# A change to a kernel

A Trainium2 kernel in raw Bass. Each change is traced through the code before it is run; then its result is given, and at the end why.

## The inputs

From the reference program:

~~~python
D_MODEL = 1024
BATCH = 1
SEQ = 256
DEPTH = 2
GRID_W = 64
CTX_LEN = 256
ROPE_THETA = 10000.0
NORM_EPS = 1e-6
SUBLN_EPS = 1e-5
LN_EPS = 1e-5
Q_BLOCK = 128
A_GROUPS = 8
A_WIDTH = D_MODEL // 2
A_GROUP_DIM = A_WIDTH // A_GROUPS
A_CHUNK = 128
B_HEADS = 4
B_HEAD_DIM = 64
B_V_DIM = 2 * B_HEAD_DIM
B_WIDTH = B_HEADS * B_V_DIM
B_QK = B_HEADS * 2 * B_HEAD_DIM
EVEN_IN = 3 * A_WIDTH + 2 * B_QK + 2 * B_WIDTH
EVEN_MIX = A_WIDTH + B_WIDTH
EVEN_SPLITS = (A_WIDTH, 2 * A_WIDTH, 3 * A_WIDTH, 3 * A_WIDTH + B_QK,
               3 * A_WIDTH + 2 * B_QK, 3 * A_WIDTH + 2 * B_QK + B_WIDTH)
C_HEADS = 8
C_NOPE = 128
C_ROPE = 64
C_V = 128
C_Q_RANK = 256
C_KV_RANK = 128
C_WIDTH = C_HEADS * C_V
ODD_IN = C_Q_RANK + C_KV_RANK + C_ROPE + C_WIDTH
ODD_SPLITS = (C_Q_RANK, C_Q_RANK + C_KV_RANK, C_Q_RANK + C_KV_RANK + C_ROPE)
N_EVEN = (DEPTH + 1) // 2
N_ODD = DEPTH // 2
F32 = jnp.float32
HEAD_DIM = 64
HEADS_A = 8
HEADS_B = 8
HEADS_C = 8
WIDTH = HEADS_A * HEAD_DIM
def setup_inputs(seed=0):
    out = dict(first_inputs(seed))
    for name, value in second_inputs(seed + 1).items():
        if name != "x":
            out[name + "_2"] = value
    return out
def setup_inputs(seed=0):
    import zlib
    import numpy as np
    out = dict(_drawn_inputs(seed))
    spreads = {}
    factors = {'norm_w': 8.0,
     'ada_b': 5.768,
     'a_bs': 8.0,
     'a_ln_w': 8.0,
     'a_ln_b': 8.0,
     'b_lq1': 8.0,
     'b_lk1': 4.053,
     'b_lq2': 189.136,
     'b_lk2': 8.0,
     'b_subln_w': 8.0,
     'c_q_norm_w': 8.0,
     'c_wq_b': 2.697,
     'c_kv_norm_w': 8.0,
     'final_w': 2.702,
     'norm_gain_2': 4.118,
     'forget_bias_2': 2.866}
    for name, (base, spread) in spreads.items():
        noise = np.random.default_rng([zlib.crc32(name.encode()), seed]).standard_normal(out[name].shape)
        drawn = base * np.exp(spread * noise) if base else spread * noise
        out[name] = __import__('jax').numpy.asarray(drawn.astype(out[name].dtype))
    for name, factor in factors.items():
        out[name] = (out[name] * factor).astype(out[name].dtype)
    return out
~~~

## The kernel

This version passes the check below. Parts that the changes do not touch are left out, as marked.

~~~python
from contextlib import ExitStack
import numpy as np
import concourse.bass as bass
import concourse.mybir as mybir
F32 = mybir.dt.float32
F32R = mybir.dt.float32r
I32 = mybir.dt.int32
ALU = mybir.AluOpType
ACT = mybir.ActivationFunctionType
AX_X = mybir.AxisListType.X
P = 128
D = 1024
KT = D // P
SEQ = 256
TOK = 512
LAT, CTX = slice(0, SEQ), slice(SEQ, TOK)
# ... lines 17 to 39 left out
NRAW, NSPLIT, NBANK = 4, 3, 3
# ... lines 41 to 44 left out
CAUSAL, FORGET, SELECT = 0, 2, 1
BRANCH_ORDER = (CAUSAL, FORGET, SELECT)
NTRIP = 12
def constants():
# ... lines 49 to 65 left out
    two = lambda a: np.concatenate([a, a], axis=0)
# ... lines 67 to 94 left out
def chunk_groups(name, i):
# ... lines 96 to 100 left out
    if name == "wkv":
        keys = [("kn", 4 * i + j, "dve" if 4 * i + j in DVE_KEYS else "act") for j in range(4)]
# ... lines 103 to 114 left out
DVE_KEYS = (4, 5)
# ... lines 116 to 159 left out
L0_IN, L0_DRAIN = 28, 2
# ... lines 161 to 218 left out
def turns_block1():
    out = [(-1, ("vec", 0))] + [(-1, ("x", k)) for k in range(KT)]
    for s in range(L0_IN + L0_DRAIN):
# ... lines 222 to 304 left out
def build_program(nc, t, out):
    with ExitStack() as ctx:
# ... lines 307 to 314 left out
        m_hi, m_lo = sb("m_hi", [P, KT * TOK], F32R), sb("m_lo", [P, KT * TOK], F32R)
        cond32 = sb("cond32", [P, KT, 32])
        x_t = sb("x_t", [P, KT, TOK])
        h_hi, h_lo = sb("h_hi", [P, KT, TOK], F32R), sb("h_lo", [P, KT, TOK], F32R)
# ... lines 319 to 327 left out
        scr = sb("scr", [P, 2, TOK])
        tanh = sb("tanh", [P, 2, TOK])
        expd = sb("expd", [P, 2, TOK])
        prob = sb("prob", [P, 2, TOK])
        prob_t = sb("prob_t", [P, 2, TOK])
# ... lines 333 to 338 left out
        rs = sb("rs", [P, TOK])
        col = sb("col", [P, 4, 4])
        gain2_0 = sb("gain2_0", [P, KT])
        small = sb("small", [P, 64])
# ... lines 343 to 354 left out
        q_e = work[:, 6144:8192].rearrange("p (h n) -> p h n", h=4)
        k_e = work[:, 8192:10240].rearrange("p (h n) -> p h n", h=4)
        v_e = work[:, 10240:12288].rearrange("p (n c) -> p n c", n=4)
        gate_b = (q_e[:, 0, :], k_e[:, 0, :], q_e[:, 1, :], k_e[:, 1, :])
        x_tok = work[:, 6144:10240].rearrange("p (n c) -> p n c", n=4)
        ws_raw = prob[:, :, :].rearrange("p a (g q) -> p (a g) q", q=P)
        ws_t = expd[:, :, :].rearrange("p a (g q) -> p (a g) q", q=P)
# ... lines 362 to 368 left out
        ckv_o, cq_o = expd[:, 0, :], expd[:, 1, :].rearrange("p (k n) -> p k n", k=2)
# ... lines 370 to 384 left out
        soft = [neg_s[:, 0, :], neg_s[:, 1, :], expd[:, 0, 0:384], expd[:, 1, 0:384]]
# ... lines 386 to 395 left out
        few_rows = slice(HEAD_DIM, N_SMALL)
        misc_sb = rope[few_rows, 1, :]
        qi_h, ki_h = x_t[:, 0:4, CTX], x_t[:, 4, CTX]
# ... lines 399 to 408 left out
        y_squares = small[:, 40:44]
        pj, sc, tr, ac = ps("pj", [P, NBANK, 512]), ps("sc", [P, 2, 512]), ps("tr", [P, 2, 512]), ps("ac", [P, 512])
# ... lines 411 to 438 left out
        sc_done, max_set, exp_set, prob_set = sem("sc_done"), sem("max_set"), sem("exp_set"), sem("prob_set")
        pv_done, o_set = sem("pv_done"), sem("o_set")
        hs_sq, hs_sum, hs_scaled = sem("hs_sq"), sem("hs_sum"), sem("hs_scaled")
        subln = small[:, 56:57]
# ... lines 443 to 447 left out
        ctx_bank = [sc[:, 1, 0:SEQ], tr[:, 0, 0:SEQ], tr[:, 1, 0:SEQ]]
        ctx_sums, ctx_rows = ac[:, 2:4], sc[:, 1, CTX]
# ... lines 450 to 459 left out
        mg_set, mg_lo = sem("mg_set"), sem("mg_lo")
        x_turned, x_copied, gain_in, out_used = sem("x_turned"), sem("x_copied"), sem("gain_in"), sem("out_used")
        y_sq, y_gained, y_act, y_dve = sem("y_sq"), sem("y_gained"), sem("y_act"), sem("y_dve")
        last_mean, last_root, last_set = sem("last_mean"), sem("last_root"), sem("last_set")
        block = ctx.enter_context(nc.Block())
        def bank(g):
            return pj[:, g % NBANK, :]
        def value_bank(name, n):
            return (bank(n) if name == "av" else (sc[:, 0, :], sc[:, 1, :], ac[:, :])[n]) if n < 3 else tr[:, 1, :]
# ... lines 469 to 474 stand in the diff
            return slice(cols.start + P * n, cols.start + P * n + P)
        def merge_turned(lay, half, n):
            use = TB + lay * NT2 + TR2_OF[("mt", (half, n))]
            tiles = (slice(None), slice(4 * half, 4 * half + 4), token_tile(EARLY[lay], n))
            return use, tr[:, use % 2, :].rearrange("p (m q) -> p m q", m=4), h_hi[tiles], h_lo[tiles]
        def y_group(half, n):
            return G2_OF[("out", 2 * half + n)]
        def y_cols(half):
            return slice(512 * half, 512 * half + 512)
# ... lines 484 to 502 left out
        def ada_bank(n):
            if n >= ADA_FIRST:
                return bank(G1_OF[("ada", n)]), bank(G1_OF[("adat", n)])
            place = (sc[:, 1, :], ac[:, :])[n % 2]
# ... lines 507 to 527 left out
        def weights_used(eng, r):
# ... lines 529 to 535 left out
            elif L0_IN + HALVED <= before < L0_IN + KT:
                eng.wait_ge(ctx_done, before - L0_IN - HALVED + 1)
            elif before >= RB + LAST * C2 + B2_IN:
# ... lines 539 to 543 left out
            elif before >= RB and is_partial(*B2_CHUNKS[(before - RB) % C2]):
# ... lines 545 to 573 left out
        def _(sp):
# ... lines 575 to 584 left out
            def load_ada(n):
# ... lines 586 to 590 left out
                for half in range(2):
                    tiles = slice(4 * half, 4 * half + 4)
# ... lines 593 to 637 left out
        def _(act):
# ... lines 639 to 656 left out
            def norm_hi(u, k, cols, shift):
# ... lines 658 to 660 left out
                else:
                    nc.scalar.activation(h_hi[:, k, cols], ntmp[:, u % 4, :], ACT.Identity,
                                         bias=shift).then_inc(n_hi, 1)
# ... lines 664 to 666 left out
            def early_h_hi(lay, k):
                if k == 0 and lay == 0:
                    act.wait_ge(gain_set, 1)
                nc.scalar.activation(h_hi[:, k, EARLY[lay]], x_t[:, k, LAT], ACT.Copy, scale=layer_gain(lay, k))\
# ... lines 671 to 682 left out
            def modulated_hi(pair, part):
                if part == 0:
                    act.wait_ge(amod_set, 2 * pair + 2)
                for v in range(4 * pair + 2 * part, 4 * pair + 2 * part + 2):
                    k, half = norm_tile(0, v)
                    norm_hi(v, k, (LAT, CTX)[half], mod[:, 0, k, half:half + 1])
# ... lines 689 to 720 left out
            nc.scalar.activation(small[:, 60:61], ones[:, 0:1], ACT.Gelu)
            split_hi(HELD)
            def l0_turned(use):
# ... lines 724 to 727 left out
                elif kind == "p":
                    if i >= 2:
                        act.wait_ge(pv_done, i - 1)
                    nk = TOK if i % 4 < 2 else SEQ
                    turned(use, prob_t[:, i % 2, 0:nk], src[:, 0:nk])
                else:
# ... lines 734 to 737 left out
                    nc.scalar.activation(expd[:, i % 2, :], src, ACT.Copy, scale=subln).then_inc(tr_free, 1)
# ... lines 739 to 742 left out
            def l0_evacuate(c):
# ... lines 744 to 753 left out
                elif kind in ("bq", "bk"):
                    n = 2 * i + (kind == "bk")
                    scale = QK_SCALE if kind == "bq" else 1.0
                    dst = q_e if kind == "bq" else k_e
                    rope_input(n, scale, src[:, LAT])
                    nc.scalar.activation(dst[:, i, CTX], src[:, CTX], ACT.Copy, scale=scale).then_inc(freed["act"], 1)
                else:
                    n = i + 4 * (kind == "az")
                    if n >= 2:
                        prev = L0_CHUNKS[c - 2]
# ... lines 764 to 776 stand in the diff
                act.wait_ge(pr_set, n + 1)
                nc.scalar.activation(m_hi[:, TOK * i:TOK * i + TOK], prod_e[:, n % NMIX, :], ACT.Copy).then_inc(m_hi_set, 1)
            n_turn = TR1_OF[("ws", 0)]
            for s in range(L0_IN + L0_DRAIN):
                while TURNS1[n_turn][0] == s - 1 and TR1[n_turn][0] not in L1_TURNS:
                    l0_turned(n_turn)
                    n_turn += 1
                for u in L0_UNITS.get(s - 2, []):
                    act.wait_ge(pv_done, slot_units(L0_UNITS, u)[-1] + 1)
                    nc.scalar.activation(o_e[:, u // 4, P * (u % 4):P * (u % 4) + P], ac[:, P * (u % 4):P * (u % 4) + P],
# ... lines 787 to 797 left out
                if HELD < s <= L0_IN:
# ... lines 799 to 802 left out
                if s == LN_RSTD:
                    act.wait_ge(ln_stat, 4)
                    after(nc.scalar.activation(lnst[:, :, 0], lnst[:, :, 7], ACT.Ln, bias=eps_ln[:, 0:1]))
                    nc.scalar.activation(lnst[:, :, 1], lnst[:, :, 0], ACT.Exp, scale=-0.5).then_inc(ln_rstd, 1)
                units = L0_UNITS.get(s, [])
                if len(units) == 2:
                    l0_exp(units[0])
                if s in ADA_OF_SLOT:
                    ada_evacuate(ADA_OF_SLOT[s])
                if HELD - AHEAD < s < L0_IN:
                    split_hi(s + AHEAD)
                if s == LAM_SLOT:
                    act.wait_ge(lam_set, 2)
                    nc.scalar.activation(small[:, 34:36], small[:, 32:34], ACT.Exp).then_inc(lam_exp, 1)
                if units:
                    l0_exp(units[-1])
# ... lines 819 to 821 left out
            for m in range(KT + 1):
                if m >= 1:
                    cols = slice(0, TOK) if m <= HALVED else LAT
                    act.wait_ge(*freed_at(G1_OF[("eout", m - 1)], None))
                    square(1, m - 1, x_t[:, m - 1, cols], cols.stop).then_inc(sq_done, 1)
                if m <= HALVED:
                    split_hi(L0_IN + m + AHEAD)
            def context_square(m):
# ... lines 830 to 832 left out
                nc.scalar.activation(scr[:, m % 2, CTX], x_t[:, m, CTX], ACT.Square).then_inc(ctx_sq, 1)
# ... lines 834 to 838 left out
            def l1_norm_hi(v0, v1):
                for v in range(v0, v1):
                    k, half = norm_tile(1, v)
                    norm_hi(2 * KT + v, k, (LAT, CTX)[half], mod[:, 1, k, half:half + 1])
# ... lines 843 to 851 left out
            def l1_evacuate(c):
                for kind, i, engine in chunk_groups(*L1_CHUNKS[c]):
# ... lines 854 to 862 left out
                    elif kind == "cq":
                        nc.scalar.activation(scr[:, i, 0:SEQ], src[:, 0:SEQ], ACT.Square).then_inc(lat_sq, 1)
                        nc.scalar.activation(cq_o[:, i, :], src[:, 0:SEQ], ACT.Copy).then_inc(freed["act"], 1)
                    elif kind == "kr":
                        rope_input(8, 1.0, src[:, LAT])
                        nc.scalar.activation(kr_o[:, CTX], src[:, CTX], ACT.Copy).then_inc(freed["act"], 1)
                    elif kind == "cz":
# ... lines 870 to 872 left out
                    elif kind == "kn":
                        nc.scalar.activation(kn_o[:, i, :], src, ACT.Copy).then_inc(freed["act"], 1)
                    elif kind == "qn":
                        nc.scalar.activation(qn_o[:, i, :], src[:, 0:SEQ], ACT.Copy, scale=MLA_SCALE).then_inc(freed["act"], 1)
                    elif kind == "qr":
# ... lines 878 to 881 left out
            for s in range(L1_IN + L1_DRAIN):
# ... lines 883 to 888 left out
                if p is not None:
                    heads, q = slice(p // 2 * 2, p // 2 * 2 + 2), slice(P * (p % 2), P * (p % 2) + P)
# ... lines 891 to 910 left out
                if s in L1_PAIR:
                    for u in (2 * L1_PAIR[s], 2 * L1_PAIR[s] + 1):
                        act.wait_ge(max_set, 32 + u + 1)
                        act.wait_ge(prob_set, 16 + u - 1)
                        n = 32 + u
                        nc.scalar.activation(expd[:, u % 2, :], sc[:, u % 2, :], ACT.Exp, bias=small[:, n % 8:n % 8 + 1],
                                             accum_out=small[:, 8 + n % 8:9 + n % 8]).then_inc(exp_set, 1)
            for m in range(KT + 1):
                if 1 <= m < KT:
                    split_hi(C0 + L1_IN + m + AHEAD)
                if m >= 1:
                    act.wait_ge(*freed_at(G1_OF[("oout", m - 1)], None))
                    early_h_hi(0, m - 1)
                    square(2, m - 1, x_t[:, m - 1, LAT], SEQ)
                    nc.scalar.activation(scr[:, (m - 1) % 2, SEQ:TOK], x_t[:, m - 1, LAT], ACT.Square,
# ... lines 926 to 928 left out
            for lay in range(LAYERS_2):
                def h_evacuate(c):
                    for kind, i, _ in chunk_groups(*B2_CHUNKS[c]):
# ... lines 932 to 938 left out
                        elif kind in ("q", "k"):
# ... lines 940 to 945 left out
                        elif kind == "v":
# ... lines 947 to 950 left out
                        elif kind == "g":
# ... lines 952 to 956 left out
                        elif kind == "merge":
# ... lines 958 to 966 left out
                def h_turned(use):
# ... lines 968 to 972 left out
                    elif kind == "cf":
                        turned(at, decay_rest[0:N_DECAY, :], src[0:N_DECAY, 0:SEQ])
                    elif kind == "mt":
# ... lines 976 to 991 left out
                for s in range(B2_IN + B2_DRAIN):
                    if lay == LAST and s - 1 in RESIDUAL_SLOT:
                        n = RESIDUAL_SLOT[s - 1]
                        act.wait_ge(x_turned, n + 1)
                        nc.scalar.activation(y_tok[:, n % 2, y_cols(n // 2)], sc[:, n % 2, :], ACT.Copy).then_inc(x_copied, 1)
# ... lines 997 to 1014 left out
                    if s == LOG_SLOT:
                        act.wait_ge(fx_set, lay + 1)
                        after(nc.scalar.activation(lfa, lf, ACT.Abs))
                        after(nc.scalar.activation(lfa, lfa, ACT.Exp, scale=-1.0))
                        nc.scalar.activation(lfa, lfa, ACT.Ln, bias=ones[:, 0:1]).then_inc(fe_set, 1)
                        nc.scalar.activation(small[:, 61:62], ones[:, 0:1], ACT.Exp)
                    for k in NORM_SLOT.get(s, ()):
                        norm_hi(4 * KT + lay * KT + k, k, NORMED[lay], None)
                    if s in IDX_SLOT:
# ... lines 1024 to 1027 left out
                        for n in (2 * m, 2 * m + 1):
                            if n >= 2:
                                act.wait_ge(is_acc, lay * 16 + 2 * (n - 1))
                            nc.scalar.activation(relu[:, n % 2, :], sc[:, n % 2, 0:384], ACT.Relu).then_inc(is_relu, 1)
                    t = PAIR_SLOT.get(s)
                    if t is not None:
                        for u in (2 * t, 2 * t + 1):
                            for i, (a, b) in enumerate(((0, 128), (128, 384))):
                                act.wait_ge(neg_set, lay * 48 + 2 * u + i + 1)
                                j = 2 * (u % 4) + i
                                nc.scalar.activation(soft[u % 4][:, a:b], soft[u % 4][:, a:b], ACT.Exp, scale=-1.0,
                                                     bias=small[:, j:j + 1], accum_out=small[:, 8 + j:9 + j])\
                                    .then_inc(exp2_set, 1)
                    t = PAIR_SLOT.get(s - 1)
                    if t is not None:
                        for u in (2 * t, 2 * t + 1):
                            act.wait_ge(recip_set, lay * 24 + u + 1)
                            for i, (a, b) in enumerate(((0, 128), (128, 384))):
                                j = 16 + 2 * (u % 4) + i
                                nc.scalar.activation(soft[u % 4][:, a:b], soft[u % 4][:, a:b], ACT.Copy, scale=small[:, j:j + 1])\
                                    .then_inc(prob2_set, 1)
                for m in range(KT + 1 if lay < LAST else 0):
                    if 1 <= m < KT:
                        split_hi(pos(B2_IN + m, lay) + AHEAD)
                    if m >= 1:
                        act.wait_ge(*freed_at(G2_OF[("out", m - 1)], lay))
                        early_h_hi(lay + 1, m - 1)
                        square(3 + lay, m - 1, x_t[:, m - 1, LAT], SEQ).then_inc(sq_done, 1)
# ... lines 1056 to 1065 left out
            nc.scalar.activation(small[:, 61:62], ones[:, 0:1], ACT.Sqrt)
# ... lines 1067 to 1079 left out
        def _(dve):
# ... lines 1081 to 1138 left out
            def norm_tmp(u, k, cols, gain, spread):
                nc.vector.scalar_tensor_tensor(ntmp[:, u % 4, :], x_t[:, k, cols], gain, sc[:, 0, spread], ALU.mult,
# ... lines 1141 to 1167 left out
            def early_h_lo(lay, k):
                dve.wait_ge(early_hi, lay * KT + k + 1)
                nc.vector.scalar_tensor_tensor(h_lo[:, k, EARLY[lay]], x_t[:, k, LAT], layer_gain(lay, k),
# ... lines 1171 to 1183 left out
            def ada_finish(n):
# ... lines 1185 to 1188 left out
                bias = vec[:, col:col + 2].rearrange("p (e a) -> p e a", a=1).broadcast_to([P, 2, 2])
                signal = ada_set if n < ADA_FIRST else freed["dve"]
                parts = ada_bank(n)[1][:, 0:2 * P].rearrange("p (e c q) -> p e q c", e=2, c=4)[:, :, 0:2, :]
                after(nc.vector.tensor_reduce(mod[:, layer, m0:m0 + 2, :], parts, AX_X, ALU.add))
                nc.vector.tensor_tensor(mod[:, layer, m0:m0 + 2, :], mod[:, layer, m0:m0 + 2, :], bias, ALU.add)\
# ... lines 1194 to 1200 left out
            def modulated_norm(layer, v0, v1, chunk=None):
                dve.wait_ge(rs_set, layer + 1)
                for v in range(v0, v1 + 1):
                    u = 2 * KT * layer + v
                    if v < v1:
                        k, half = norm_tile(layer, v)
                        norm_tmp(u, k, (LAT, CTX)[half], amod[:, layer, half, k:k + 1], (LAT, CTX)[half])
                    if chunk is not None and v == v0 + 1:
                        split_lo(chunk)
                    if v > v0:
                        k, half = norm_tile(layer, v - 1)
                        norm_lo(u - 1, k, (LAT, CTX)[half], mod[:, layer, k, half:half + 1])
# ... lines 1213 to 1222 left out
            neg_lam = small[:, 36:37]
# ... lines 1224 to 1234 left out
            def l0_evacuate(c):
# ... lines 1236 to 1238 left out
                g = G1_OF[(kind, i)]
                if kind in ("bq", "bk"):
                    n = 2 * i + (kind == "bk")
                    dve.wait_ge(rope_in, n + 1)
                    rotate(rope[:, n % 2, :], (q_e if kind == "bq" else k_e)[:, i, LAT], ax_cos, ax_sin, AX_SHUFFLE)
                elif kind == "az":
                    dst = product_place(i)
                    silu_times_2(g, 4 + i, dst, TOK)
                    nc.vector.scalar_tensor_tensor(dst, dst, 0.5, gate_e[:, i, :], ALU.mult, ALU.mult).then_inc(pr_set, 1)
# ... lines 1248 to 1258 stand in the diff
                j = 2 * u % 8
                r0, r1 = small[:, 16 + j:17 + j], small[:, 17 + j:18 + j]
                dve.wait_ge(exp_set, 2 * u + 2)
                dve.wait_ge(tr_done, TR1_OF[("p", u - 2)] + 1 if u >= 2 else TR1_OF[("ws", 1)] + 1)
                after(nc.vector.reciprocal(small[:, 16 + j:18 + j], small[:, 8 + j:10 + j]))
                after(nc.vector.tensor_tensor(r1, r1, neg_lam, ALU.mult))
                dst = prob[:, u % 2, 0:nk]
                after(nc.vector.tensor_scalar(dst, expd[:, 0, 0:nk], r0, None, ALU.mult))
                nc.vector.scalar_tensor_tensor(dst, expd[:, 1, 0:nk], r1, dst, ALU.mult, ALU.add).then_inc(prob_set, 1)
            def product_lo(i):
                n = MIX_ORDER.index(i)
                dve.wait_ge(m_hi_set, n + 1)
                cols = slice(TOK * i, TOK * i + TOK)
                nc.vector.tensor_tensor(m_lo[:, cols], prod_e[:, n % NMIX, :], m_hi[:, cols].bitcast(F32), ALU.subtract)\
                    .then_inc(m_lo_set, 1)
            def head_sum(h):
                dve.wait_ge(hs_sq, h + 1)
                squares = scr[:, h % 2, :].rearrange("p (i d) -> p i d", i=4)
                nc.vector.tensor_reduce(lnst[:, 3, 4 * (h % 2):4 * (h % 2) + 4], squares, AX_X, ALU.add).then_inc(hs_sum, 1)
# ... lines 1278 to 1286 left out
            def head_end(h):
                dve.wait_ge(tr_free, TR1_OF[("ht", h)] + 1)
                nc.vector.tensor_tensor(product_place(4 + h), expd[:, h % 2, :], gate_b[h], ALU.mult).then_inc(pr_set, 1)
            for s in range(L0_IN + L0_DRAIN):
                if s == LAM_SLOT:
                    dve.wait_ge(lam_in, 16 * (4 + LAYERS_2))
                    for j in range(2):
                        nc.vector.tensor_tensor_reduce(lamt[:, 2 * j, :], lamt[:, 2 * j, :], lamt[:, 2 * j + 1, :], 1.0, 0.0,
                                                       ALU.mult, ALU.add, small[:, 32 + j:33 + j]).then_inc(lam_set, 1)
                if s == LAM_SLOT + 1:
                    dve.wait_ge(lam_exp, 1)
                    after(nc.vector.tensor_tensor(neg_lam, small[:, 35:36], small[:, 34:35], ALU.subtract))
# ... lines 1299 to 1319 left out
                if s in (MIX_SLOT, MIX_SLOT + 1):
                    for m in range(2 * (s - MIX_SLOT), 2 * (s - MIX_SLOT) + 2):
                        dve.wait_ge(sc_mix, m + 1)
                        biased = prod_e[:, m % 2, :]
                        bias = bias_s[:, P * m:P * m + P].rearrange("p (a q) -> p a q", a=1).broadcast_to([P, 4, P])
                        nc.vector.tensor_tensor(biased.rearrange("p (n q) -> p n q", n=4),
                                                sc[:, m % 2, :].rearrange("p (n q) -> p n q", n=4), bias, ALU.add)\
# ... lines 1327 to 1329 left out
                units = L0_UNITS.get(s, [])
                if units:
                    l0_max(units[0])
                if 1 <= s <= L0_IN:
# ... lines 1334 to 1339 left out
                if len(units) == 2:
                    l0_normalise(units[0])
                    l0_max(units[1])
                if HELD - AHEAD < s < L0_IN:
                    split_lo(s + AHEAD)
                if units:
                    l0_normalise(units[-1])
# ... lines 1347 to 1352 left out
            for m in range(KT + 1):
                if m >= 1:
                    g = G1_OF[("eout", m - 1)]
                    proj_ready(dve, g, None)
                    last = nc.vector.scalar_tensor_tensor(x_t[:, m - 1, LAT], bank(g)[:, LAT], mod[:, 0, 2 * KT + m - 1, 0:1],
                                                          x_t[:, m - 1, LAT], ALU.mult, ALU.add)
                    if m <= HALVED:
                        last = nc.vector.scalar_tensor_tensor(x_t[:, m - 1, CTX], bank(g)[:, CTX],
                                                              mod[:, 0, 2 * KT + m - 1, 1:2], x_t[:, m - 1, CTX], ALU.mult, ALU.add)
                    last.then_inc(freed["dve"], 1)
                if m >= 2:
                    add_square(1, m - 2, TOK if m - 2 < HALVED else SEQ)
                if m <= HALVED:
                    split_lo(L0_IN + m + AHEAD)
            norm_rsqrt(1, 2)
            def context_residual(m):
                dve.wait_ge(ctx_done, m - HALVED + 1)
                nc.vector.scalar_tensor_tensor(x_t[:, m, CTX], ctx_bank[m - HALVED], mod[:, 0, 2 * KT + m, 1:2],
                                               x_t[:, m, CTX], ALU.mult, ALU.add).then_inc(ctx_res, 1)
            def l1_tmp(v):
                k, half = norm_tile(1, v)
                cols, rows = ((LAT, sc[:, 0, LAT]), (CTX, ctx_rows))[half]
                u = 2 * KT + v
                nc.vector.scalar_tensor_tensor(ntmp[:, u % 4, :], x_t[:, k, cols], amod[:, 1, half, k:k + 1], rows,
                                               ALU.mult, ALU.mult).then_inc(n_tmp, 1)
            def l1_lo(v):
                k, half = norm_tile(1, v)
                norm_lo(2 * KT + v, k, (LAT, CTX)[half], mod[:, 1, k, half:half + 1])
# ... lines 1381 to 1408 left out
            def l1_evacuate(c):
                for kind, i, _ in chunk_groups(*L1_CHUNKS[c]):
                    g = G1_OF[(kind, i)]
                    if kind == "kr":
                        dve.wait_ge(rope_in, 9)
                        rotate(rope[:, 0, :], kr_o[:, LAT], ax_cos, ax_sin, AX_SHUFFLE)
                    elif kind == "qr":
                        dve.wait_ge(*freed_at(g, None))
                        rotate(rope[:, (9 + i) % 2, :], qr_o[:, i, :], ax_cos, ax_sin, AX_SHUFFLE)
                    elif kind == "cz":
                        silu_times_2(g, 8 + i, x_t[:, i, CTX], SEQ)
                    elif kind == "vm":
# ... lines 1421 to 1428 left out
            for s in range(L1_IN + L1_DRAIN):
                if s == LAT_SLOT + 1:
                    dve.wait_ge(lat_rs, 2)
                    nc.vector.scalar_tensor_tensor(ntmp[:, 0:2, :].rearrange("p a n -> p (a n)"), ckv_o,
                                                   vec[:, V_KVN:V_KVN + 1], sc[:, 0, :], ALU.mult, ALU.mult).then_inc(lat_tmp, 1)
# ... lines 1434 to 1446 left out
                if s == LAT_SLOT:
                    dve.wait_ge(lat_rs, 1)
                    for k in range(2):
                        nc.vector.scalar_tensor_tensor(ntmp[:, 2 + k, :], cq_o[:, k, :], vec[:, V_QN + k:V_QN + k + 1],
                                                       sc[:, 1, LAT], ALU.mult, ALU.mult).then_inc(lat_tmp, 1)
# ... lines 1452 to 1455 left out
                if p is not None:
                    heads, q = slice(p // 2 * 2, p // 2 * 2 + 2), slice(P * (p % 2), P * (p % 2) + P)
# ... lines 1458 to 1462 left out
                if s in L1_PAIR:
                    dve.wait_ge(sc_done, 32 + L1_PAIR[s] + 1)
                    for u in (2 * L1_PAIR[s], 2 * L1_PAIR[s] + 1):
                        n = 32 + u
                        nc.vector.tensor_reduce(small[:, n % 8:n % 8 + 1], sc[:, u % 2, :], AX_X, ALU.max, negate=True)\
                            .then_inc(max_set, 1)
# ... lines 1469 to 1472 left out
                if p is not None:
                    heads, q = slice(p // 2 * 2, p // 2 * 2 + 2), slice(P * (p % 2), P * (p % 2) + P)
# ... lines 1475 to 1478 left out
                if s in L1_PAIR:
                    for u in (2 * L1_PAIR[s], 2 * L1_PAIR[s] + 1):
# ... lines 1481 to 1484 left out
                        after(nc.vector.reciprocal(small[:, 16 + j:17 + j], small[:, 8 + j:9 + j]))
                        nc.vector.tensor_scalar(prob[:, u % 2, :], expd[:, u % 2, :], small[:, 16 + j:17 + j], None, ALU.mult)\
# ... lines 1487 to 1493 left out
            for m in range(KT + 1):
                if m >= 1:
                    g = G1_OF[("oout", m - 1)]
                    proj_ready(dve, g, None)
                    nc.vector.scalar_tensor_tensor(x_t[:, m - 1, LAT], bank(g)[:, LAT], mod[:, 1, 2 * KT + m - 1, 0:1],
                                                   x_t[:, m - 1, LAT], ALU.mult, ALU.add).then_inc(freed["dve"], 1)
                if m >= 2:
                    add_square(2, m - 2, TOK)
# ... lines 1502 to 1507 left out
            add_square(2, KT - 1, TOK)
            two_norms_rsqrt(2, 2)
            tile_cols = ((0, 128), (128, 384))
            for lay in range(LAYERS_2):
                masks = (mask[:, P:SEQ], mask)
                def h_evacuate(c):
                    for kind, i, _ in chunk_groups(*B2_CHUNKS[c]):
# ... lines 1515 to 1518 left out
                        elif kind == "g":
# ... lines 1520 to 1527 left out
                        elif kind == "y":
# ... lines 1529 to 1565 left out
                def head_scores(u):
# ... lines 1567 to 1571 left out
                    for i, (a, b) in enumerate(tile_cols):
                        bias = sel[:, a:b] if branch == SELECT else masks[i]
                        col = 2 * (u % 4) + i
                        nc.vector.tensor_tensor_reduce(soft[u % 4][:, a:b], bank_s[:, u % 2, a:b], bias, -1.0, 3e38, ALU.add,
                                                       ALU.min, small[:, col:col + 1]).then_inc(neg_set, 1)
                def head_reciprocal(u):
                    j = 2 * (u % 4)
                    dve.wait_ge(exp2_set, lay * 48 + 2 * u + 2)
                    nc.vector.reciprocal(small[:, 16 + j:18 + j], small[:, 8 + j:10 + j]).then_inc(recip_set, 1)
# ... lines 1581 to 1584 left out
                def h_norm(k0, k1):
                    for k in range(k0, k1):
                        u = 4 * KT + lay * KT + k
                        if k < KT:
                            nc.vector.scalar_tensor_tensor(ntmp[:, u % 4, :], x_t[:, k, LAT], layer_gain(lay, k),
                                                           sc[:, 0, factor], ALU.mult, ALU.mult).then_inc(n_tmp, 1)
# ... lines 1591 to 1593 left out
                for s in range(B2_IN + B2_DRAIN):
# ... lines 1595 to 1603 left out
                    if s == 3:
                        h_norm(6, KT + 1)
                        if lay == 0:
                            nc.vector.tensor_scalar(rs[:, 0:SEQ], sc[:, 0, 0:SEQ], 1.0, None, ALU.mult).then_inc(x_set, 1)
# ... lines 1608 to 1731 left out
        def _(pe):
# ... lines 1733 to 1740 left out
            def chunk_terms(kind, i, c, lay):
                wh, wl = split_views(pos(c, lay))
                kt = wh.shape[1]
                if kind in ("au", "bq", "bk", "az", "bz", "ckv", "kr"):
                    return [(wh[:, k, :], wl[:, k, :], h_hi[:, k, :], h_lo[:, k, :]) for k in range(kt)], TOK
                if kind in ("cq", "cz"):
                    return [(wh[:, k, :], wl[:, k, :], h_hi[:, k, LAT], h_lo[:, k, LAT]) for k in range(kt)], SEQ
                if kind in ("q", "k", "g"):
                    return [(wh[:, k, :], wl[:, k, :], h_hi[:, k, NORMED[lay]], h_lo[:, k, NORMED[lay]]) for k in range(kt)], SEQ
                if kind == "eout":
                    return [(wh[:, k, :], wl[:, k, :], m_hi[:, TOK * k:TOK * k + TOK], m_lo[:, TOK * k:TOK * k + TOK])
                            for k in range(kt)], TOK
# ... lines 1753 to 1755 left out
                if kind == "kn":
                    a = slice(P * (i % 4), P * (i % 4) + P)
                    return [(wh[:, 0, a], wl[:, 0, a], kvn_hi, kvn_lo)], TOK
                if kind == "vm":
                    a = slice(P * i[1], P * i[1] + P)
                    return [(kvn_hi[:, a], kvn_lo[:, a], wh[:, 0, TOK:2 * TOK], wl[:, 0, TOK:2 * TOK])], TOK
                if kind == "qn":
                    a = slice(P * (i % 2), P * (i % 2) + P)
                    return [(wh[:, k, a], wl[:, k, a], cqn_hi[:, k, :], cqn_lo[:, k, :]) for k in range(kt)], SEQ
                if kind == "qr":
                    a = slice(2 * P, 3 * P)
# ... lines 1767 to 1787 left out
            def project_tokens(c, lay):
# ... lines 1789 to 1795 left out
                for n in range(2):
# ... lines 1797 to 1799 left out
                    for e in range(2):
                        k = 2 * j + e
                        if kind == "branch":
                            rows = g_hi[:, 4 * b + k, P * n:P * n + P], g_lo[:, 4 * b + k, P * n:P * n + P]
                        else:
                            tok = token_tile(NORMED[lay], n)
                            rows = h_hi[:, k, tok], h_lo[:, k, tok]
                        last = products(bank(g), (*rows, wh[:, e, :], wl[:, e, :]), k == 0, k == kt - 1)
# ... lines 1808 to 1811 left out
            def condition(n):
                if n >= ADA_FIRST:
                    group_bank_free(pe, G1_OF[("ada", n)], None)
                elif n >= 2:
# ... lines 1816 to 1840 left out
            def spread(s, nt):
                pe.wait_ge(col_set, s + 1)
                for i in range(nt):
                    last = nc.tensor.matmul(sc[:, 0, P * i:P * i + P], col[:, 2, i:i + 1].broadcast_to([P, P]), ident,
# ... lines 1845 to 1852 left out
            def value_part(name, j, e, tiles=range(4)):
# ... lines 1854 to 1857 left out
                for n in tiles:
                    tok = slice(P * n, P * n + P)
# ... lines 1860 to 1867 left out
                    elif e == 1 and n == 3:
# ... lines 1869 to 1901 left out
            def l0_scores(u):
                h, i = u // 4, u % 4
                keys = slice(0, TOK) if i < 2 else CTX
                if i == 0:
                    pe.wait_ge(rope_out, 2 * h + 2)
                    pe.wait_ge(*freed_at(G1_OF[("bk", h)], None))
                for a in range(2):
                    if u == 0:
                        pe.wait_ge(sc_mixed, 4)
# ... lines 1911 to 1918 stand in the diff
                for j in range(nk // P):
                    last = nc.tensor.transpose(tr[:, use % 2, P * j:P * j + P], src[:, P * j:P * j + P], ident)
                last.then_inc(tr_done, 1)
            def l0_turn_probs(u):
                turn_probs(TR1_OF[("p", u)], (prob_set, u + 1), prob[:, u % 2, :], TOK if u % 4 < 2 else SEQ)
            def l0_values(u):
                h, i = u // 4, u % 4
                tiles = range(4) if i < 2 else range(2, 4)
                pe.wait_ge(tr_free, TR1_OF[("p", u)] + 1)
# ... lines 1928 to 1941 left out
            for s in range(L0_IN + L0_DRAIN):
                units = L0_UNITS.get(s, [])
                if s in (MIX_SLOT, MIX_SLOT + 1):
# ... lines 1945 to 1948 left out
                    for m in range(2 * (s - MIX_SLOT), 2 * (s - MIX_SLOT) + 2):
                        if m >= 2:
                            pe.wait_ge(sc_mixed, m - 1)
                        for n in range(4):
                            for e in range(2):
                                g = 2 * m + e
                                last = nc.tensor.matmul(sc[64 * e:64 * e + 64, m % 2, P * n:P * n + P],
                                                        vt_e[:, n, 64 * g:64 * g + 64], ws_t[:, g, :], start=True, stop=True)
                        last.then_inc(sc_mix, 1)
                if units:
                    l0_scores(units[0])
                if s in ADA_OF_SLOT:
                    condition(ADA_OF_SLOT[s])
                for u in L0_UNITS.get(s - 1, []):
                    l0_turn_probs(u)
                if s in HEAD_TURN:
# ... lines 1965 to 1971 stand in the diff
                elif s in VALUE_CHUNKS and s >= HELD:
                    for e in range(2):
                        value_part(*L0_CHUNKS[s], e)
                elif HELD <= s < L0_IN:
                    project(s)
                if s in ADA_OF_SLOT:
                    condition_turn(ADA_OF_SLOT[s])
                for u in L0_UNITS.get(s - 1, []):
                    l0_values(u)
# ... lines 1981 to 1990 left out
            for m, part in ((0, (0.0, early)), (1, (0.0, early)), (0, (early, 1.0)), (1, (early, 1.0))):
                project(L0_IN + m, part=part, moving=ready, order=MIX_ORDER)
            for m in range(2, HALVED):
                project(L0_IN + m, order=MIX_ORDER)
            def half_project(m, cols, dst):
                wh, wl = split_views(pos(L0_IN + m, None))
                for n, k in enumerate(MIX_ORDER):
                    a = slice(TOK * k + cols.start, TOK * k + cols.stop)
                    last = products(dst, (wh[:, k, :], wl[:, k, :], m_hi[:, a], m_lo[:, a]), n == 0, n == KT - 1)
                return last
            for m in range(HALVED, KT):
                g = G1_OF[("eout", m)]
                pe.wait_ge(lo_done, L0_IN + m + 1)
                group_bank_free(pe, g, None)
                half_project(m, LAT, bank(g)[:, LAT]).then_inc(proj_done, 1)
            pe.wait_ge(tr_free, TR1_OF[("p1", 0)])
            for m in range(HALVED, KT):
                half_project(m, CTX, ctx_bank[m - HALVED]).then_inc(ctx_done, 1)
                if m == HALVED:
                    sum_squares(1, 2)
                elif m == HALVED + 1:
# ... lines 2012 to 2018 left out
            def l1_scores(p):
                hp, q = p // 2, slice(P * (p % 2), P * (p % 2) + P)
# ... lines 2021 to 2025 left out
                for e in range(2):
                    nc.tensor.matmul(sc[:, e, :], qn_o[:, 2 * hp + e, q], kn_o[:, 2 * hp + e, :], start=True, stop=False)
                for e in range(2):
                    rows = slice(64 * e, 64 * e + 64)
                    last = nc.tensor.matmul(sc[:, e, :], qr_o[rows, hp, q], kr_o[rows, :], start=False, stop=True)
                last.then_inc(sc_done, 1)
# ... lines 2032 to 2042 left out
            def l1_turn(p):
                for u in (2 * p, 2 * p + 1):
                    turn_probs(TR1_OF[("p1", u)], (prob_set, 16 + u + 1), prob[:, u % 2, :], TOK)
# ... lines 2046 to 2054 left out
            for s in range(L1_IN):
# ... lines 2056 to 2059 left out
                if s < L1_IN:
# ... lines 2061 to 2064 left out
                    elif name == "wkv":
                        ready = (lat_lo, lambda k: 2)
                    elif name == "wq":
# ... lines 2068 to 2072 left out
                    elif s == LAT_SLOT:
                        project(C0 + s, part=(0.0, 0.25))
                        latent_spread(sc[:, 1, :], q_stat, 2, 1)
# ... lines 2076 to 2081 left out
                        latent_spread(sc[:, 0, :], kv_stat, 4, 2)
                        project(C0 + s, part=(0.875, 1.0))
                    elif s == 2:
# ... lines 2085 to 2091 left out
                    elif s == 3:
# ... lines 2093 to 2099 left out
                    elif s >= 2:
# ... lines 2101 to 2119 left out
            for lay in range(LAYERS_2):
# ... lines 2121 to 2126 left out
                HALVES = (slice(0, 64), slice(64, 128))
                def index_scores(m):
                    pe.wait_ge(rope_out, ROPES1 + lay * ROPES2 + ROPE_ORDER.index(("qi", m // 2)) + 1)
                    pe.wait_ge(neg_set, lay * 48 + 4 * (m + 1))
                    for e, rows in enumerate(HALVES):
                        nc.tensor.matmul(sc[:, e, 0:128], qi_h[rows, m, 0:P], ki_h[rows, 0:P], start=True, stop=True)
                    for e, rows in enumerate(HALVES):
                        last = nc.tensor.matmul(sc[:, e, 128:384], qi_h[rows, m, P:SEQ], ki_h[rows, :], start=True, stop=True)
                    last.then_inc(is_done, 1)
                def duo_scores(n):
                    forget, decay = BRANCH_ORDER[n // 2] == FORGET, decays[lay]
                    pairs = ((2 * n, sc), (2 * n + 1, tr))
# ... lines 2139 to 2149 left out
                    for pair, banks in pairs:
                        q, k = q_h[:, pair % NQK, :], k_h[:, pair % NQK, :]
                        for e, rows in enumerate(HALVES):
                            nc.tensor.matmul(banks[:, e, 0:128], q[rows, 0:P], k[rows, 0:P], start=True, stop=not forget)
                        for e, rows in enumerate(HALVES):
                            last = nc.tensor.matmul(banks[:, e, 128:384], q[rows, P:SEQ], k[rows, :], start=not forget,
# ... lines 2156 to 2165 left out
                def duo_values(n):
# ... lines 2167 to 2171 left out
                    for t in range(2):
                        c0, v = SEQ * t, v_h[:, :, P * (2 * n % 4 + t):P * (2 * n % 4 + t) + P]
                        for e, rows in enumerate(HALVES):
                            nc.tensor.matmul(ac[rows, c0:c0 + SEQ], v[:, 0, rows], soft_t[2 * t + e][:, 0:SEQ], start=True,
                                             stop=False)
                        for e, rows in enumerate(HALVES):
                            last = nc.tensor.matmul(ac[rows, c0 + P:c0 + SEQ], v[:, 1, rows], soft_t[2 * t + e][:, SEQ:384],
# ... lines 2179 to 2198 left out
                for s in range(B2_IN):
# ... lines 2200 to 2239 left out
                    if lay == LAST and s in RESIDUAL_SLOT:
# ... lines 2241 to 2245 left out
                        for m in range(4):
                            last = nc.tensor.transpose(sc[:, n % 2, P * m:P * m + P],
# ... lines 2248 to 2310 left out
~~~

## The check

Each version is built for the chip and then run in the instruction-level simulator with its race detector on. The run must end, and the outputs must be finite and agree with the reference within bounds. A version can fail by a data race, a semaphore race, a deadlock, NaN or inf, wrong values, a read of memory that it has not written, or a refusal by the build. The simulator fills memory that was never written with NaN and refuses most reads of bytes that still belong to an earlier tile.

## Change 1, to the kernel above

~~~diff
--- before.py
+++ after.py
@@ -469,6 +469,8 @@
         def layer_gain(lay, k):
             c = V_GAIN2 + KT * lay + k
             return vec[:, c:c + 1] if lay else gain2_0[:, k:k + 1]
+        def unit_cols(u):
+            return (slice(0, TOK), slice(0, TOK), LAT, CTX)[u % 4]
         def square_sums(s, nt):
             return sc[:, 1, 0:nt] if s in (2, 3) else ac[:, 0:nt]
         def token_tile(cols, n):
@@ -764,13 +766,14 @@
                         act.wait_ge(*freed_at(G1_OF[prev], None))
                     nc.scalar.activation(tanh[:, n % 2, :], src, ACT.Tanh, scale=0.5).then_inc(tanh_set, 1)
             def l0_exp(u):
-                nk = TOK if u % 4 < 2 else SEQ
+                keys = unit_cols(u)
+                nk = keys.stop - keys.start
                 for a in range(2):
                     n = 2 * u + a
                     act.wait_ge(max_set, n + 1)
                     if u >= 1:
                         act.wait_ge(prob_set, u)
-                    nc.scalar.activation(expd[:, a, 0:nk], sc[:, a, 0:nk], ACT.Exp, bias=small[:, n % 8:n % 8 + 1],
+                    nc.scalar.activation(expd[:, a, 0:nk], sc[:, a, keys], ACT.Exp, bias=small[:, n % 8:n % 8 + 1],
                                          accum_out=small[:, 8 + n % 8:9 + n % 8]).then_inc(exp_set, 1)
             def product_hi(i):
                 n = MIX_ORDER.index(i)
@@ -1248,11 +1251,10 @@
                 elif kind == "bz":
                     silu_times_2(g, i, gate_b[i], TOK)
             def l0_max(u):
-                nk = TOK if u % 4 < 2 else SEQ
                 for a in range(2):
                     n = 2 * u + a
                     dve.wait_ge(sc_done, n + 1)
-                    nc.vector.tensor_reduce(small[:, n % 8:n % 8 + 1], sc[:, a, 0:nk], AX_X, ALU.max, negate=True)\
+                    nc.vector.tensor_reduce(small[:, n % 8:n % 8 + 1], sc[:, a, unit_cols(u)], AX_X, ALU.max, negate=True)\
                         .then_inc(max_set, 1)
             def l0_normalise(u):
                 nk = TOK if u % 4 < 2 else SEQ
@@ -1911,8 +1913,13 @@
                     else:
                         pe.wait_ge(exp_set, 2 * u - 1 + a)
                     rows = slice(64 * a, 64 * a + 64)
-                    nc.tensor.matmul(sc[:, a, 0:TOK if i < 2 else SEQ], q_e[rows, h, P * i:P * i + P], k_e[rows, h, keys],
+                    nc.tensor.matmul(sc[:, a, unit_cols(u)], q_e[rows, h, P * i:P * i + P], k_e[rows, h, keys],
                                      start=True, stop=True).then_inc(sc_done, 1)
+                if i == 2:
+                    for a in range(2):
+                        rows = slice(64 * a, 64 * a + 64)
+                        nc.tensor.matmul(sc[:, a, unit_cols(u + 1)], q_e[rows, h, 3 * P:4 * P], k_e[rows, h, keys],
+                                         start=True, stop=True).then_inc(sc_done, 1)
             def turn_probs(use, ready, src, nk):
                 pe.wait_ge(*ready)
                 turn_bank(use)
@@ -1965,7 +1972,7 @@
                     project(s, part=(0.0, 0.75))
                     turn_heads(HEAD_TURN[s])
                     project(s, part=(0.75, 1.0))
-                elif s < L0_IN and len(units) == 2:
+                elif s < L0_IN and len(units) == 2 and units[1] % 4 == 1:
                     project(s, part=(0.0, 0.5))
                     l0_scores(units[1])
                     project(s, part=(0.5, 1.0))
~~~

### Trace

1. The diff, in order.
- `unit_cols(u)`: new helper. u%4 = 0, 1 give columns 0:512, 2 gives LAT = 0:256, 3 gives CTX = 256:512.
- `l0_exp`: ACT now reads `sc[:, a, keys]`; the output `expd[:, a, 0:nk]` and semaphores `max_set`, `prob_set`, `exp_set` stay.
- `l0_max`: DVE reads `sc[:, a, unit_cols(u)]`; `sc_done`, `max_set`, and `small` are as before.
- `l0_scores`: PE writes `sc[:, a, unit_cols(u)]`. For i == 2, it adds two matmuls for unit u+1 into columns 256:512 of both sc banks, each incrementing `sc_done`.
- Slot loop on PE: the mid-chunk `l0_scores(units[1])` runs only if `units[1] % 4 == 1`.

2. Shapes. `k_e[rows, h, keys]` with `keys = CTX` has 256 columns, and `sc[:, a, LAT]` or `sc[:, a, CTX]` has 256. The new stationary operand `q_e[rows, h, 3 * P:4 * P]` is 128 columns, equal to the old slice at i = 3. In `l0_exp`, `nk = keys.stop - keys.start` is 512, 512, 256, 256. `LAT` and `CTX` both have explicit starts and stops. `sc` is [P, 2, 512] in fp32, so each a is one 2 KiB bank and no output crosses a bank.

3. Does the count of `sc_done` still match? For h = 0: unit 0 adds 2 (total 2), unit 1 adds 2 (4), call u = 2 adds 4 (8), and unit 3 has no call of its own if the slots pair as (0,1), (2,3). `l0_max(3)` waits for 7 and 8, and unit 4 begins at 9. The last head ends at 32, and layer 1 starts with `wait_ge(sc_done, 32 + L1_PAIR[s] + 1)`. The total agrees. The definition of `L0_UNITS` is left out; the new guard fits pairs whose first member is even.

4. Are the scores of unit 3 written before use, and on the right side? PE issues LAT a=0 (sc_done 5), LAT a=1 (6), CTX a=0 (7), CTX a=1 (8). `l0_max(3)` with a = 0 has n = 6 and waits for 7, the CTX write of bank 0. With a = 1 it waits for 8. `l0_exp(3)` follows `max_set` 7 and 8. The Trainium skill's TensorE page says matmuls complete in program order, so the counts name the right writes.

5. Does the new write overwrite live scores? Before LAT a = 0 at u = 2, PE waits `exp_set >= 2*2 - 1 + 0` = 3, and for a = 1 it waits for 4. Thus both exps of unit 1 have finished by the time the CTX matmuls are issued. At u = 4 the waits are 7 and 8, unit 3's exps. No byte of either half is lost.

6. `start=True` on CTX a = 0 clears the bits of the whole bank, but data stays and the LAT group was already one closed matmul. Nothing accumulates there, so values survive.

7. Do DVE and ACT meet in one bank? DVE runs `l0_max(units[0])`, then `l0_normalise(units[0])`, which waits `exp_set >= 2*u + 2`, then `l0_max(units[1])`. For u = 2 that is 6, so both LAT exps end before DVE touches the CTX half. The two readers are kept apart.

8. Do PE and DVE meet in one bank? DVE for unit 2, a = 0, n = 4: `dve.wait_ge(sc_done, n + 1)` passes at 5, the completion of LAT a = 0. It then reads bank 0, columns 0:256, on all 128 partitions. PE still has LAT a = 1 in bank 1 and then CTX a = 0, which writes bank 0, columns 256:512, on the same partitions. The added loop has no wait. Could something else hold it? The last PE waits before it are `exp_set` 3 and 4, about unit 1. Nothing tells PE that `max_set` reached 5 or that exp 5 ended.

9. Following the times: after `sc_done` = 5, PE runs one matmul of 256 columns in bank 1 while DVE starts a 256-element `tensor_reduce`, which takes at least 267 ns at 0.96 GHz. PE then enters bank 0 with nothing to order it. If DVE is late, the same question holds for `sc_done` = 6 with CTX a = 1 against DVE's read of bank 1. ACT's `l0_exp(2)` at a = 0, released by `max_set` 5, is likewise not ordered with the CTX writes.

10. Is disjointness of columns enough? The Trainium skill's PSUM page says that two engines on the same bank and quadrant at once collide even at disjoint columns, that the hardware does not arbitrate, and that guarding must be by bank and quadrant. Here all four quadrants are shared, so different bytes are no defence.

11. Before the change, each score bank received one matmul per unit, and the next write to it waited for that bank's exp, so no reader shared the bank with PE. The ACT evacuation of `ac` waits `pv_done` for `slot_units(L0_UNITS, u)[-1] + 1`, the last unit of the slot, although columns differ per unit. This bank-wide care is missing in the new loop.

12. The same pattern recurs at u = 6, 10, 14 (h = 1, 2, 3). At u = 14, call waits are 27 and 28, DVE is released at 29, and CTX a = 0 follows without a wait.

13. Remaining hunk: with pair (2,3) the slot falls to the later branches, where `project(s)` or `value_part` runs whole. These use their own bank guards, partly left out. No increment is lost, since CTX scores were issued at the slot start. A cycle is not visible: PE waits for less than before.

14. Weighing: counts, shapes and values hold, and neither a deadlock nor a stale read appears. The one open place is PE's write of `sc[:, 0, CTX]` for unit 3 beside DVE's read of `sc[:, 0, LAT]` for unit 2, unordered in one bank, repeated in each head. The forecast is a PSUM bank conflict reported at the first head's unit 2; the doubt is whether the detector takes whole banks or bytes.

Verdict before the run: it fails with a data race (chance of passing: 25 in 100).

### Result

The version failed with a data race.

~~~text
PsumBankConflict: PSUM bank conflict (core 0): DVE READ(sc) and the earlier PE WRITE(sc) both use PSUM bank 3, partitions 0-31, and nothing orders them: the earlier instruction is PE instruction #700 and engine DVE is only synchronized with PE instructions through #698.
Prior Instruction I-7009 :  PE Matmult out=[dt.float32@sc_set+256:[[1024, 128], [1, 256]]] in=[dt.float32@work_set+8448:[[12288, 64], [1, 256]], dt.float32@work_set+6528:[[12288, 64], [1, 128]]] start_tensor_calc=True stop_tensor_calc=True tile_size=(64, 128) tile_position=(0, 0)  update:S[sc_done]++1
Current Instruction I-3538 : DVE TensorReduce wait:S[sc_done]>=5 out=[dt.float32@small_set+4:[[64, 128], [1, 1]]] in=[dt.float32@sc_set:[[1024, 128], [1, 256]]] op=AluOpType.max axis=AxisListType.X negate=True  update:S[max_set]++1
~~~

## Trying a fix

Steps 8 and 10 found this fault. `TensorReduce` waits `sc_done>=5`, ordering it only through PE #698, while #700 writes `sc_set+256` in bank 3. The repair must hold DVE until both CTX writes end, at count `2 * u + 4`; waiting in `l0_max` keeps the early issue and every count.

~~~diff
--- before.py
+++ after.py
@@ -1254,5 +1254,5 @@
                 for a in range(2):
                     n = 2 * u + a
-                    dve.wait_ge(sc_done, n + 1)
+                    dve.wait_ge(sc_done, 2 * u + 4 if u % 4 == 2 else n + 1)
                     nc.vector.tensor_reduce(small[:, n % 8:n % 8 + 1], sc[:, a, unit_cols(u)], AX_X, ALU.max, negate=True)\
                         .then_inc(max_set, 1)
~~~

For u = 2 both maxima wait for 8, and for u = 6, 10 and 14 for 16, 24 and 32. PE issues all four increments in one call without waiting for `max_set`, so no cycle arises. ACT follows DVE through `max_set`, which orders its reads too. The next PE writes still wait for unit 3's exps. The remaining risk is the left-out slot table: a unit of index 3 alone in a slot would issue its scores twice. Chance of passing: 88 in 100.

The patched version passed the check.

The run confirms that waiting in `l0_max` closes the conflict; the patched version was not run on a chip. It cures the fault, with slightly more order than needed. "until both CTX writes end" is too strong: a = 0 needs count 7, a = 1 needs 8, so `n + 3` would do. With 8, unit 2's first maximum, which reads bank 0, also waits for the CTX write of bank 1, which it need not; the CTX write of bank 0 has to be ordered with it in any cure. The lone-unit risk was a guess about left-out slots.

## Why change 1 failed

The rule that decides the case is in the Trainium skill's PSUM page: two engines may not be in one bank and quadrant at once, even at different columns. Before the change each score bank took one matmul per unit, and the next write waited for the previous unit's exp, so every reader of the bank had finished.

On a chip that page gives `PSUM_COLLISION` (status 1004) and mostly wrong read data where the accesses overlap. Nothing prevents that overlap in the failing version, though it was not run there.

The trace in hindsight. Step 8 decided it, with the right pair, and step 10 supplied the bank rule. The doubt in step 14, "whether the detector takes whole banks or bytes", is settled: it reports disjoint columns of one bank. Step 9 also lists DVE's read of bank 1 beside CTX a = 1, and ACT's `l0_exp(2)` beside the CTX writes. The message names neither; the patched version closes both, since DVE waits for both CTX writes and ACT waits for `max_set`, which DVE raises only after them. So "The one open place" in step 14 is too narrow. Steps 3 and 13 rested on the unprinted `L0_UNITS`, and step 13 also on bank guards partly left out; the report does not depend on them.

To carry over. When a change packs two matmul outputs into halves of one PSUM bank, check that every read of one half by another engine is ordered against every write to the same bank and quadrant, not only against the write of its own columns. Either the read waits for the write, or the write waits for the read.
